# Fewer same-engine semaphore waits in the decay-exponent builder and the score-placement loop

A Trainium2 kernel in raw Bass, reviewed for correctness before it was run.

## The reference

~~~python
import math
import jax, jax.numpy as jnp
from jax import lax
import numpy as np
D_MODEL = 1024
BATCH = 1
SEQ = 128
DEPTH = 2
DEC_BATCH = 1
DEC_SEQ = 256
PAST_LEN = 128
GRID_W = 64
EPS = 1e-6
NEG_BIG = -1e30
ATTN_QBLK = 128
A_HEADS = 4
A_DIM = 32
ROPE_BASE = 10000.0
B_HEADS = 4
B_DK = 64
B_DV = 64
B_CHUNK = 32
C_HEADS = 4
C_DIM = 64
NA_WIN_H = 8
NA_WIN_W = 16
NA_QW = 16
NA_KW = NA_QW + NA_WIN_W
D_GROUPS = 4
D_GROUP_DIM = 64
A_W = A_HEADS * 2 * A_DIM
B_KW = B_HEADS * B_DK
B_VW = B_HEADS * B_DV
C_W = C_HEADS * C_DIM
D_W = D_GROUPS * D_GROUP_DIM
MIX_W = A_W + B_VW + C_W + D_W
PROJ_SPLITS = (A_W, A_W, A_W, B_KW, B_KW, B_KW, B_VW, B_VW, C_W, C_W, C_W, D_W)
PROJ_W = 3 * A_W + 3 * B_KW + 2 * B_VW + 3 * C_W + D_W
N_EXPERTS = 16
N_GROUPS = 4
TOP_K = 2
D_EXPERT = 512
kernel_name = "hybrid_dit_prefix_step"
def rmsnorm(x, g):
    xf = x.astype(jnp.float32)
    y = xf * lax.rsqrt(jnp.mean(xf * xf, axis=-1, keepdims=True) + EPS)
    return (y * g.astype(jnp.float32)).astype(x.dtype)
def split_heads(t, n, d):
    b, l, _ = t.shape
    return t.reshape(b, l, n, d).transpose(0, 2, 1, 3)
def merge_heads(t):
    b, h, l, d = t.shape
    return t.transpose(0, 2, 1, 3).reshape(b, l, h * d)
def axial_rope(t):
    l = t.shape[2]
    nf = A_DIM // 4
    freqs = ROPE_BASE ** (-jnp.arange(nf, dtype=jnp.float32) / nf)
    pos = jnp.arange(l)
    row = (pos // GRID_W).astype(jnp.float32)
    col = (pos % GRID_W).astype(jnp.float32)
    ang = jnp.concatenate([row[:, None] * freqs, col[:, None] * freqs], axis=-1)
    cos = jnp.cos(ang).astype(t.dtype)
    sin = jnp.sin(ang).astype(t.dtype)
    tp = t.reshape(t.shape[:-1] + (A_DIM // 2, 2))
    t0, t1 = tp[..., 0], tp[..., 1]
    out = jnp.stack([t0 * cos - t1 * sin, t0 * sin + t1 * cos], axis=-1)
    return out.reshape(t.shape)
def to_query_blocks(q):
    b, h, l, d = q.shape
    qb = min(ATTN_QBLK, l)
    return q.reshape(b, h, l // qb, qb, d).transpose(2, 0, 1, 3, 4)
def from_query_blocks(o):
    nb, b, h, qb, d = o.shape
    return o.transpose(1, 2, 0, 3, 4).reshape(b, h, nb * qb, d)
def diff_attention(q1, q2, k1, k2, v, lam):
    scale = A_DIM ** -0.5
    def one(qs):
        qa, qb = qs
        p1 = jax.nn.softmax(jnp.einsum("bhqd,bhkd->bhqk", qa, k1).astype(jnp.float32) * scale, axis=-1)
        p2 = jax.nn.softmax(jnp.einsum("bhqd,bhkd->bhqk", qb, k2).astype(jnp.float32) * scale, axis=-1)
        w = (p1 - lam * p2).astype(v.dtype)
        return jnp.einsum("bhqk,bhkv->bhqv", w, v)
    return from_query_blocks(lax.map(one, (to_query_blocks(q1), to_query_blocks(q2))))
def softmax_attention(q, k, v):
    scale = q.shape[-1] ** -0.5
    def one(qb):
        p = jax.nn.softmax(jnp.einsum("bhqd,bhkd->bhqk", qb, k).astype(jnp.float32) * scale, axis=-1)
        return jnp.einsum("bhqk,bhkv->bhqv", p.astype(v.dtype), v)
    return from_query_blocks(lax.map(one, to_query_blocks(q)))
def hgrn2_chunked(q, k, v, logf, s0):
    bsz, h, l, dk = q.shape
    dv = v.shape[-1]
    n = l // B_CHUNK
    r = lambda t: t.astype(jnp.float32).reshape(bsz, h, n, B_CHUNK, t.shape[-1])
    q, k, v, lf = r(q), r(k), r(v), r(logf)
    b = jnp.cumsum(lf, axis=3)
    b_last = b[:, :, :, -1:, :]
    causal = jnp.tril(jnp.ones((B_CHUNK, B_CHUNK), dtype=bool))[:, :, None]
    diff = b[:, :, :, :, None, :] - b[:, :, :, None, :, :]
    decay = jnp.where(causal, jnp.exp(jnp.where(causal, diff, 0.0)), 0.0)
    attn = jnp.einsum("bhntk,bhntsk,bhnsk->bhnts", q, decay, k)
    o_intra = jnp.einsum("bhnts,bhnsv->bhntv", attn, v)
    q_dec = q * jnp.exp(b)
    k_dec = k * jnp.exp(b_last - b)
    kv = jnp.einsum("bhnsk,bhnsv->nbhkv", k_dec, v)
    g = jnp.exp(b_last[:, :, :, 0, :]).transpose(2, 0, 1, 3)
    def step(s, xs):
        kv_n, g_n = xs
        return g_n[..., None] * s + kv_n, s
    s_final, s_prev = lax.scan(step, s0.astype(jnp.float32), (kv, g))
    o_inter = jnp.einsum("bhntk,nbhkv->bhntv", q_dec, s_prev)
    return (o_intra + o_inter).reshape(bsz, h, l, dv), s_final
def hgrn2_mixer(bq, bff, bfb, bv, bg, lb_f, lb_b, norm_g, s0_f, s0_b):
    bsz, l, _ = bq.shape
    q = split_heads(jax.nn.silu(bq.astype(jnp.float32)), B_HEADS, B_DK)
    v = split_heads(bv.astype(jnp.float32), B_HEADS, B_DV)
    def forget(z, lb):
        z = split_heads(z.astype(jnp.float32), B_HEADS, B_DK)
        lb = lb.astype(jnp.float32).reshape(B_HEADS, 1, B_DK)
        f = lb + (1.0 - lb) * jax.nn.sigmoid(z)
        i = (1.0 - lb) * jax.nn.sigmoid(-z)
        return jnp.log(f), i
    logf_f, k_f = forget(bff, lb_f)
    logf_b, k_b = forget(bfb, lb_b)
    o_f, s_f = hgrn2_chunked(q, k_f, v, logf_f, s0_f)
    flip = lambda t: jnp.flip(t, axis=2)
    o_b, s_b = hgrn2_chunked(flip(q), flip(k_b), flip(v), flip(logf_b), s0_b)
    o = rmsnorm(o_f + flip(o_b), norm_g)
    o = merge_heads(o) * jax.nn.silu(bg.astype(jnp.float32))
    return o.astype(bq.dtype), s_f, s_b
def na_latent(q, k, v, rpb, ctx_k, ctx_v):
    bsz, h, s, dh = q.shape
    rows = s // GRID_W
    wr = min(NA_WIN_H, rows)
    ncb = GRID_W // NA_QW
    r = np.arange(rows)
    row_idx = np.clip(r - wr // 2, 0, rows - wr)[:, None] + np.arange(wr)[None, :]
    nb = np.arange(ncb)
    col_idx = np.clip(nb * NA_QW - NA_WIN_W // 2, 0, GRID_W - NA_KW)[:, None] + np.arange(NA_KW)[None, :]
    qcol = nb[:, None] * NA_QW + np.arange(NA_QW)[None, :]
    cs = np.clip(qcol - NA_WIN_W // 2, 0, GRID_W - NA_WIN_W)
    valid = (col_idx[:, None, :] >= cs[:, :, None]) & (col_idx[:, None, :] < cs[:, :, None] + NA_WIN_W)
    dc_idx = np.clip(col_idx[:, None, :] - qcol[:, :, None] + NA_WIN_W - 1, 0, 2 * NA_WIN_W - 2)
    dr_idx = row_idx - r[:, None] + NA_WIN_H - 1
    bias = rpb.astype(jnp.float32)[:, dr_idx[:, None, None, :, None], dc_idx[None, :, :, None, :]]
    bias = jnp.where(valid[None, None, :, :, None, :], bias, NEG_BIG).reshape(h, rows, ncb, NA_QW, wr * NA_KW)
    kg = k.reshape(bsz, h, rows, GRID_W, dh)
    vg = v.reshape(bsz, h, rows, GRID_W, dh)
    ri = row_idx[:, None, :, None]
    ci = col_idx[None, :, None, :]
    kb = kg[:, :, ri, ci].reshape(bsz, h, rows, ncb, wr * NA_KW, dh)
    vb = vg[:, :, ri, ci].reshape(bsz, h, rows, ncb, wr * NA_KW, dh)
    qb = q.reshape(bsz, h, rows, ncb, NA_QW, dh)
    scale = dh ** -0.5
    s_loc = jnp.einsum("bhrnqd,bhrnkd->bhrnqk", qb, kb).astype(jnp.float32) * scale + bias
    s_ctx = jnp.einsum("bhrnqd,bhcd->bhrnqc", qb, ctx_k).astype(jnp.float32) * scale
    p = jax.nn.softmax(jnp.concatenate([s_loc, s_ctx], axis=-1), axis=-1).astype(v.dtype)
    nloc = wr * NA_KW
    o = jnp.einsum("bhrnqk,bhrnkd->bhrnqd", p[..., :nloc], vb) + jnp.einsum("bhrnqc,bhcd->bhrnqd", p[..., nloc:], ctx_v)
    return o.reshape(bsz, h, s, dh)
def fourier_mix(u):
    b, l, _ = u.shape
    uf = u.astype(jnp.float32).reshape(b, l, D_GROUPS, D_GROUP_DIM)
    y = jnp.fft.fftn(uf, axes=(1, 3), norm="ortho").real
    return y.reshape(b, l, D_W).astype(u.dtype)
def moe(h, router_w, router_b, w_gate, w_up, w_down):
    t = h.shape[0]
    per = N_EXPERTS // N_GROUPS
    scores = jax.nn.sigmoid((h @ router_w).astype(jnp.float32))
    sel = scores + router_b.astype(jnp.float32)
    group_score = jnp.sum(lax.top_k(sel.reshape(t, N_GROUPS, per), 2)[0], axis=-1)
    best = jnp.argmax(group_score, axis=-1)
    in_group = (jnp.arange(N_EXPERTS) // per)[None, :] == best[:, None]
    _, idx = lax.top_k(jnp.where(in_group, sel, NEG_BIG), TOP_K)
    w = jnp.take_along_axis(scores, idx, axis=-1)
    w = w / jnp.sum(w, axis=-1, keepdims=True)
    gates = jnp.sum(jax.nn.one_hot(idx, N_EXPERTS, dtype=jnp.float32) * w[..., None], axis=1)
    a = jnp.einsum("td,edf->tef", h, w_gate)
    u = jnp.einsum("td,edf->tef", h, w_up)
    z = jax.nn.silu(a) * u * gates[:, :, None].astype(h.dtype)
    return jnp.einsum("tef,efd->td", z, w_down)
def trunk_layer(x, mod, layer_idx, norm1_g, norm2_g, w_in, w_out, lam_qk, subln_g, lb_f, lb_b, hgrn_norm_g, rpb,
                router_w, router_b, w_gate, w_up, w_down, ctx):
    bsz, l, _ = x.shape
    latent = ctx is not None
    shift1, scale1, gate1, shift2, scale2, gate2 = jnp.split(mod, 6, axis=-1)
    h = rmsnorm(x, norm1_g) * (1 + scale1) + shift1
    offsets = [int(o) for o in np.cumsum(PROJ_SPLITS)[:-1]]
    aq, ak, av, bq, bff, bfb, bv, bg, cq, ck, cv, du = jnp.split(h @ w_in, offsets, axis=-1)
    aq = aq.reshape(bsz, l, A_HEADS, 2, A_DIM).transpose(0, 2, 3, 1, 4)
    ak = ak.reshape(bsz, l, A_HEADS, 2, A_DIM).transpose(0, 2, 3, 1, 4)
    q1, q2, k1, k2 = aq[:, :, 0], aq[:, :, 1], ak[:, :, 0], ak[:, :, 1]
    va = split_heads(av, A_HEADS, 2 * A_DIM)
    if latent:
        q1, q2, k1, k2 = axial_rope(q1), axial_rope(q2), axial_rope(k1), axial_rope(k2)
    ka = jnp.concatenate([k1, k2], axis=-1)
    if latent:
        ka_all = jnp.concatenate([ctx[0], ka], axis=2)
        va_all = jnp.concatenate([ctx[1], va], axis=2)
    else:
        ka_all, va_all = ka, va
    lam_init = 0.8 - 0.6 * math.exp(-0.3 * layer_idx)
    lq = lam_qk.astype(jnp.float32)
    lam = jnp.exp(jnp.sum(lq[0] * lq[1])) - jnp.exp(jnp.sum(lq[2] * lq[3])) + lam_init
    o_a = diff_attention(q1, q2, ka_all[..., :A_DIM], ka_all[..., A_DIM:], va_all, lam)
    o_a = merge_heads(rmsnorm(o_a, subln_g) * (1.0 - lam_init))
    if latent:
        s0_f, s0_b = ctx[4][:, 0], ctx[4][:, 1]
    else:
        s0_f = jnp.zeros((bsz, B_HEADS, B_DK, B_DV), jnp.float32)
        s0_b = s0_f
    o_b, s_f, s_b = hgrn2_mixer(bq, bff, bfb, bv, bg, lb_f, lb_b, hgrn_norm_g, s0_f, s0_b)
    qc, kc, vc = split_heads(cq, C_HEADS, C_DIM), split_heads(ck, C_HEADS, C_DIM), split_heads(cv, C_HEADS, C_DIM)
    if latent:
        o_c = na_latent(qc, kc, vc, rpb, ctx[2], ctx[3])
    else:
        o_c = softmax_attention(qc, kc, vc)
    o_d = fourier_mix(du)
    mixed = jnp.concatenate([o_a, o_b, merge_heads(o_c), o_d], axis=-1) @ w_out
    x = x + gate1 * mixed
    h2 = rmsnorm(x, norm2_g) * (1 + scale2) + shift2
    x = x + gate2 * moe(h2.reshape(bsz * l, -1), router_w, router_b, w_gate, w_up, w_down).reshape(bsz, l, -1)
    if latent:
        return x
    return x, (ka, va, kc, vc, jnp.stack([s_f, s_b], axis=1).astype(x.dtype))
def setup_inputs(seed: int = 0) -> dict:
    key = jax.random.key(seed)
    ks = jax.random.split(key, 26)
    f32 = jnp.float32
    nrm = lambda k, shape, s: jax.random.normal(k, shape, f32) * s
    return {
        "x_prompt": nrm(ks[0], (BATCH, SEQ, D_MODEL), 1.0),
        "x_sample": nrm(ks[1], (DEC_BATCH, DEC_SEQ, D_MODEL), 1.0),
        "cache_diff_k": nrm(ks[2], (DEC_BATCH, DEPTH, A_HEADS, PAST_LEN, 2 * A_DIM), 1.0),
        "cache_diff_v": nrm(ks[3], (DEC_BATCH, DEPTH, A_HEADS, PAST_LEN, 2 * A_DIM), 1.0),
        "cache_na_k": nrm(ks[4], (DEC_BATCH, DEPTH, C_HEADS, PAST_LEN, C_DIM), 1.0),
        "cache_na_v": nrm(ks[5], (DEC_BATCH, DEPTH, C_HEADS, PAST_LEN, C_DIM), 1.0),
        "state_hgrn": nrm(ks[6], (DEC_BATCH, DEPTH, 2, B_HEADS, B_DK, B_DV), 0.5),
        "c": nrm(ks[7], (DEC_BATCH, D_MODEL), 1.0),
        "c_ctx": nrm(ks[8], (D_MODEL,), 1.0),
        "norm1_g": 1.0 + nrm(ks[9], (DEPTH, D_MODEL), 0.05),
        "norm2_g": 1.0 + nrm(ks[10], (DEPTH, D_MODEL), 0.05),
        "ada_w": nrm(ks[11], (DEPTH, D_MODEL, 6 * D_MODEL), 0.5 * D_MODEL ** -0.5),
        "ada_b": nrm(ks[12], (DEPTH, 6 * D_MODEL), 0.02),
        "w_in": nrm(ks[13], (DEPTH, D_MODEL, PROJ_W), D_MODEL ** -0.5),
        "w_out": nrm(ks[14], (DEPTH, MIX_W, D_MODEL), MIX_W ** -0.5),
        "diff_lambda": nrm(ks[15], (DEPTH, 4, A_DIM), 0.1),
        "diff_subln_g": 1.0 + nrm(ks[16], (DEPTH, 2 * A_DIM), 0.05),
        "hgrn_lb_logits": nrm(ks[17], (DEPTH, 2, B_KW), 0.5),
        "hgrn_norm_g": 1.0 + nrm(ks[18], (DEPTH, B_DV), 0.05),
        "na_rpb": nrm(ks[19], (DEPTH, C_HEADS, 2 * NA_WIN_H - 1, 2 * NA_WIN_W - 1), 0.5),
        "router_w": nrm(ks[20], (D_MODEL, N_EXPERTS), D_MODEL ** -0.5),
        "router_b": nrm(ks[21], (N_EXPERTS,), 0.01),
        "moe_w_gate": nrm(ks[22], (DEPTH, N_EXPERTS, D_MODEL, D_EXPERT), D_MODEL ** -0.5),
        "moe_w_up": nrm(ks[23], (DEPTH, N_EXPERTS, D_MODEL, D_EXPERT), D_MODEL ** -0.5),
        "moe_w_down": nrm(ks[24], (DEPTH, N_EXPERTS, D_EXPERT, D_MODEL), D_EXPERT ** -0.5),
        "final_norm_g": 1.0 + nrm(ks[25], (D_MODEL,), 0.05),
    }
def reference(x_prompt, x_sample, cache_diff_k, cache_diff_v, cache_na_k, cache_na_v, state_hgrn, c, c_ctx,
              norm1_g, norm2_g, ada_w, ada_b, w_in, w_out, diff_lambda, diff_subln_g, hgrn_lb_logits, hgrn_norm_g,
              na_rpb, router_w, router_b, moe_w_gate, moe_w_up, moe_w_down, final_norm_g):
    lb_sm = jax.nn.softmax(hgrn_lb_logits.astype(jnp.float32), axis=0)
    lb_all = jnp.cumsum(lb_sm, axis=0) - lb_sm[0:1]
    xp, xs = x_prompt, x_sample
    dk_l, dv_l, nk_l, nv_l, hs_l = [], [], [], [], []
    for l in range(DEPTH):
        mod_ctx = (jax.nn.silu(c_ctx) @ ada_w[l] + ada_b[l])[None, None, :]
        mod_lat = (jax.nn.silu(c) @ ada_w[l] + ada_b[l])[:, None, :]
        shared = (norm1_g[l], norm2_g[l], w_in[l], w_out[l], diff_lambda[l], diff_subln_g[l], lb_all[l, 0],
                  lb_all[l, 1], hgrn_norm_g[l], na_rpb[l], router_w, router_b, moe_w_gate[l], moe_w_up[l],
                  moe_w_down[l])
        xp, (dk, dv, nk, nv, hs) = trunk_layer(xp, mod_ctx, l, *shared, None)
        dk_l.append(dk)
        dv_l.append(dv)
        nk_l.append(nk)
        nv_l.append(nv)
        hs_l.append(hs)
        xs = trunk_layer(xs, mod_lat, l, *shared,
                         (cache_diff_k[:, l], cache_diff_v[:, l], cache_na_k[:, l], cache_na_v[:, l], state_hgrn[:, l]))
    y_prompt = rmsnorm(xp, final_norm_g)
    y_sample = rmsnorm(xs, final_norm_g)
    new_diff_k = jnp.stack(dk_l, axis=1)
    new_diff_v = jnp.stack(dv_l, axis=1)
    new_na_k = jnp.stack(nk_l, axis=1)
    new_na_v = jnp.stack(nv_l, axis=1)
    new_state_hgrn = jnp.stack(hs_l, axis=1)
    return (y_prompt, y_sample, new_diff_k, new_diff_v, new_na_k, new_na_v, new_state_hgrn)
_drawn_inputs = setup_inputs
def setup_inputs(seed=0):
    import zlib
    import numpy as np
    out = dict(_drawn_inputs(seed))
    spreads = {}
    factors = {'state_hgrn': 8.0, 'hgrn_norm_g': 4.049}
    for name, (base, spread) in spreads.items():
        noise = np.random.default_rng([zlib.crc32(name.encode()), seed]).standard_normal(out[name].shape)
        drawn = base * np.exp(spread * noise) if base else spread * noise
        out[name] = __import__('jax').numpy.asarray(drawn.astype(out[name].dtype))
    for name, factor in factors.items():
        out[name] = (out[name] * factor).astype(out[name].dtype)
    return out
~~~

## The kernel before

This version passed the check below.

Parts that the change does not touch are left out, as marked.

~~~python
import math
from contextlib import ExitStack
import numpy as np
import concourse.bass as bass
from concourse import mybir
F32 = mybir.dt.float32
U32 = mybir.dt.uint32
ALU = mybir.AluOpType
ACT = mybir.ActivationFunctionType
AX = mybir.AxisListType.X
P = 128
D = 1024
KC = D // P
L = 2
NT = 3
T = NT * P
H = 4
HP = 2
GRID_W = 64
EPS = 1e-6
NE = 16
FE = 512
FC = FE // P
BANKS = 8
SLOTS = 4
ESLOTS = 6
BLK = 4096
LEVELS = [64, 32, 16, 8, 4, 2, 1]
NLEV = len(LEVELS)
GRAM = NLEV + 1
DCOLS = 2 * NLEV * P + 4 * P + 2
TINY = 2.0 ** -60
RPB_H, RPB_W = 15, 31
RPER = 2 * GRID_W - 1
ADA_FIRST = [0, 1, 2, 3]
ADA_REST = list(range(4, 12))
WIN_ORDER = [2, 0, 1, 3, 4, 5]
EXP_PER_BODY = 4
CAP = 96
MAXOV = 7
QT = 32
NOWHERE = 1 << 20
EMPTY = 1024
EJOBS = ["xt0", "xt1", "zt", "a", "dn0", "dn1", "u"]
NBODY = NE // EXP_PER_BODY
LATE = 2
HELD = [4, None]
BETWEEN = [[(l, j) for j in ADA_REST] for l in range(L)]
AHEAD = [[(l + 1, j) for j in ADA_FIRST if l + 1 < L] for l in range(L)]
PRE = [[("ada", 0, j) for j in ADA_FIRST if l == 0] + [("win", l, j) for j in WIN_ORDER] + [("ada", m, j) for m, j in BETWEEN[l]]
       + [("wout", l, j) for j in range(2)] + [("ada", m, j) for m, j in AHEAD[l]] for l in range(L)]
MIX_SLOTS = [[0, 1, 2, 3] + [0, 1, 2, 3, 0, 1] + [2, 0, 1, 2, 0, 1, 2, 0] + [1, 2] + [0, 1, 2, 0],
             [3, 1, 2, 0, 1, 2] + [0, 1, 2, 0, 1, 2, 0, 1] + [2, 0]]
EXPERT_SLOTS = [[3, 4, 5, 1, 2, 0], [3, 4, 5, 1, 2, 0]]
assert all(len(a) == len(b) for a, b in zip(PRE, MIX_SLOTS))
SLOT_OF, NTH, BEFORE, LAST_IN = {}, {}, {}, {}
# ... lines 57 to 60 left out
MOD_ORDER = [(0, j) for j in ADA_FIRST] + [blk for l in range(L) for blk in BETWEEN[l] + AHEAD[l]]
MOD_BANK = 7
assert all(j % 4 == n % 4 for n, (_, j) in enumerate(MOD_ORDER))
assert 3 * NE % ESLOTS == 0 and 3 * EXP_PER_BODY % ESLOTS == 0
ISSUE = []
# ... lines 66 to 71 left out
UNITS = [(t, hp) for t in range(NT) for hp in range(HP)]
ATT = [(m, t, h) for m in "AC" for t in range(NT) for h in range(H)]
NUNIT = len(UNITS)
FIRST_C = NT * H
PER_UNIT = 4
DENSE = {(0, 0): [("cq", 0)], (0, 2): [("cq", 1)], (1, 0): [("ck", 0)], (1, 2): [("ck", 1)], (2, 0): [("cvdu", 0)],
# ... lines 78 to 80 left out
NORM_A = FIRST_C + 4
WO_ORDER = [0, 1, 4, 5, 6, 7, 2, 3]
AQ, AK, AV, BV, BG, CV, DU = 0, 256, 512, 768, 1024, 1280, 1536
PTOK = 1792
# ... lines 85 to 146 left out
def hybrid_step(nc, x_prompt, x_sample, cache_diff_k, cache_diff_v, cache_na_k, cache_na_v, state_hgrn, ada_w, ada_b,
# ... lines 148 to 151 left out
    with ExitStack() as ctx:
        def sb(name, shape, dt=F32):
            return ctx.enter_context(nc.sbuf_tensor(name, shape, dt))
        def sem(name):
            return ctx.enter_context(nc.semaphore(name))
# ... lines 157 to 182 left out
        ps = ctx.enter_context(nc.psum_tensor("ps", [P, BANKS, 512], F32))
        def carve(buf, at, *shape):
            names = "abcde"[:len(shape)]
            v = buf[:, at:at + int(np.prod(shape))]
            if len(shape) == 1:
                return v
            return v.rearrange(f"p ({' '.join(names)}) -> p {' '.join(names)}", **dict(zip(names, shape)))
        def strided(v, offset, *dims):
            return bass.AP(v.tensor, v.offset + offset, [list(v.ap[0])] + [list(d) for d in dims])
        hT = carve(extra[:, 1, :], 0, KC, T)
# ... lines 193 to 226 left out
        Z = carve(dbuf, 0, 2, HP, T)
        E = carve(dbuf, 2 * HP * T, 2, HP, T)
        F = carve(dbuf, 4 * HP * T, 2, HP, T)
# ... lines 230 to 301 left out
        eqv, oh1, oh2, rest, slotc = (rtr(NT * 4, 4) for _ in range(5))
        both, tmp3 = strided(oh1, 0, [NT * NE, 2], [NE, NT], [1, NE]), rtr(2, NT, NE)
        slotf = rtr(NT, 2)
        place6, kept = rtr(2 * NT), rtr(2 * NT)
# ... lines 306 to 331 left out
        table = nc.dram_tensor("slot_table", (NE * T, 4), U32, kind="Internal").ap()
        hrow = nc.dram_tensor("hidden_rows", (T, D), F32, kind="Internal").ap()
        yrow = nc.dram_tensor("expert_rows", (2 * T, D), F32, kind="Internal").ap()
        skew = nc.dram_tensor("skew_rows", (L * H * RPB_H, GRID_W, RPER), F32, kind="Internal").ap()
        d_cache, d_state, d_bias, d_fin = (sem(n) for n in ("cache_landed", "state_landed", "bias_landed", "final_gain_landed"))
        ch_dve, ch_act, ch_pool = (sem(n) for n in ("vector_step", "scalar_step", "pool_step"))
        s_expc, s_sc, s_lbl, s_lbe = (sem(n) for n in ("exp_c_ready", "silu_c_ready", "init_exponents_ready", "init_exps_ready"))
        s_ss, s_xn = (sem(n) for n in ("sumsq_ready", "xnorm_ready"))
# ... lines 340 to 355 left out
        def place_of(job):
            return ps[:, bank(job)[0], :]
        def ready(eng, job, i=0):
            b, nth = bank(job, i)
            eng.wait_ge(full[b], nth)
            return ps[:, b, :]
        def moved(eng, job, i=0):
            b, nth = bank(job, i)
            eng.wait_ge(free[b], nth)
        def release(eng, ins, job, i=0):
            b, nth = bank(job, i)
            ins.then_inc(free[b], 1)
            eng.wait_ge(free[b], nth)
        last_job = {}
        for l in range(L):
            for j, job in zip(WIN_ORDER, [("z", l, 1, 1), ("aqk", l, 2), ("av", l, 2), ("bvg", l, 2), ("ck", l, 1), ("cvdu", l, 2)]):
                last_job[("win", l, j)] = job
            for j in range(2):
                last_job[("wout", l, j)] = ("wo", l, j, NT - 1)
        def block_read(sp, blk):
            if blk[0] == "ada":
                sp.wait_ge(s_rows, MOD_ORDER.index(blk[1:]) + 1)
            elif blk[0] == "expert":
                kind, e = queued(blk[2])
                ready(sp, (kind, blk[1]), e)
            else:
                ready(sp, last_job[blk])
        def queued(q):
            if q < 2:
                return ("a", "u")[q], 0
            if q == 3 * NE - 1:
                return "dn1", NE - 1
            e, kind = divmod(q + 1, 3)
            return ("a", "u", "dn1")[kind], e - (kind == 2)
        def queue_place(kind, e):
            return next(q for q in range(3 * NE) if queued(q) == (kind, e))
        def exponents(eng, step, l, u):
            t, hp = UNITS[u]
            c2, out = C2[:, hp, t, :], dec[u % 2]
            for n, m in enumerate(LEVELS):
                M, nb = 2 * m, P // (2 * m)
                ref = strided(c2, m, [129, 2], [M, nb], [0, m])
                right, left = (strided(c2, 1 + o_, [P, 2], [M, nb], [1, m]) for o_ in (m, 0))
                step(eng.tensor_tensor(strided(out, n * 2 * P + P + m, [-P, 2], [M, nb], [1, m]), right, ref, ALU.subtract))
                step(eng.tensor_tensor(strided(out, n * 2 * P, [P, 2], [M, nb], [1, m]), ref, left, ALU.subtract))
            at = NLEV * 2 * P
            step(eng.tensor_copy(out[:, at:at + P], c2[:, 1:129]))
            step(eng.tensor_copy(out[:, at + 3 * P:at + 4 * P], c2[:, 129:257]))
            step(eng.tensor_scalar(out[:, at + P:at + 2 * P], c2[:, 129:257], -1.0, c2[:, 257:258], ALU.mult, ALU.add))
            step(eng.tensor_scalar(out[:, at + 2 * P:at + 3 * P], c2[:, 1:129], -1.0, c2[:, 128:129], ALU.mult, ALU.add))
            eng.tensor_copy(out[:, at + 4 * P:at + 4 * P + 2], strided(c2, 128, [129, 2])).then_inc(s_diff, 1)
            eng.wait_ge(s_diff, l * len(UNITS) + u + 1)
        def gate_of(e):
            at = slice(e, e + 1) if isinstance(e, int) else bass.ds(e, 1)
            return lst[:, at, 2].bitcast(F32)
        def stored(eng, l, i, c):
            n = 16 * ((NE - LATE) // 2 * l + c // 2)
            if isinstance(i, int):
                if n + 16 * (EXP_PER_BODY // 2) * i > 0:
                    eng.wait_ge(d_sc[c % 2], n + 16 * (EXP_PER_BODY // 2) * i)
            else:
                eng.wait_ge(d_sc[c % 2], i * (16 * (EXP_PER_BODY // 2)) + n)
        block = ctx.enter_context(nc.Block())
        @block.sync
        def _(sp):
            sp.dma_start(par[:, :], params).then_inc(d_par, 16)
            def overflow_weights(l):
                o_ = ov[l]
                sp.wait_ge(s_nov, l + 1)
                n_ov = sp.value_load(ovt[0:1, 0:1], min_val=0, max_val=MAXOV)
                with sp.If(n_ov > 0):
                    for q in range(3, ESLOTS):
                        blk = ("expert", l, q)
                        sp.wait_ge(landed[SLOT_OF[blk]], 16 * NTH[blk])
# ... lines 430 to 471 left out
                                     src.rearrange("(k p) n -> p k n", p=P)).then_inc(landed[n], 16)
                moved(sp, ("lst", l))
                sp.wait_ge(s_late, l + 1)
                for s in range(2):
                    for b in range(2):
                        moved(sp, ("gbc", l, 1, s, b))
                for b in range(2):
                    sp.wait_ge(d_sc[b], 16 * ((NE - LATE) // 2) * (l + 1))
                for t in range(NT):
                    for k in range(2):
                        sp.dma_start(yr[k][:, t, :], yrow.rearrange("(t p k) d -> t k p d", t=NT, k=2)[t, k]).then_inc(d_yr[t], 16)
            for t in range(NT):
                sp.wait_ge(s_y, t + 1)
                sp.dma_start(y_sample[0, (t - 1) * P:t * P] if t else y_prompt[0], xn[:, t, :]).then_inc(d_y, 16)
            sp.wait_ge(d_y, 16 * NT)
            sp.wait_ge(d_out, 16 * 3 * L)
            sp.wait_ge(d_nk, 16 * L)
        @block.gpsimd
        def _(pool):
            n_pool = [0]
            def step(ins):
                n_pool[0] += 1
                ins.then_inc(ch_pool, 1)
                pool.wait_ge(ch_pool, n_pool[0])
            pool.dma_start(const[:, :], consts).then_inc(d_const, 16)
            pool.dma_start(mflat[:, 0:L * 128], diff_lambda.rearrange('l a d -> (l a d)').partition_broadcast(P)).then_inc(d_row, 16)
            pool.dma_start(gsub[:, 0, :, :], diff_subln_g.partition_broadcast(P)).then_inc(d_row, 16)
            pool.dma_start(gsub[:, 1, :, :], hgrn_norm_g.partition_broadcast(P)).then_inc(d_row, 16)
            step(pool.memset(wrt[:, :, :], 0.0))
            step(pool.memset(S0[:, :, :, :], 0.0))
            pool.dma_start(wrt[:, :, 0:NE], router_w.rearrange("(k p) n -> p k n", p=P)).then_inc(d_row, 16)
            pool.dma_start(rbias[:, :], router_b.partition_broadcast(P)).then_inc(d_row, 16)
            pool.wait_ge(landed[SLOTS - 1], 16)
            pool.dma_start(mk[:, :, :], masks.rearrange("p (g n) -> p g n", g=GRAM)).then_inc(d_tabs, 16)
            pool.dma_start(pay[:, :, :, :], slots0[:, 4 * NE * NT:].rearrange("p (t k w) -> p t k w", t=NT, k=2)).then_inc(d_tabs, 16)
            for l in range(L):
                if l:
                    moved(pool, ("ao", l - 1, len(ATT) - 1))
                for n, src in enumerate((cache_diff_k, cache_diff_v, cache_na_k, cache_na_v)):
                    pool.dma_start(cachek[:, n, :, :], src[0, l].rearrange("h p d -> p h d")).then_inc(d_cache, 16)
                for hp in range(HP):
                    for d in range(2):
                        for h2 in range(2):
                            r = slice(64 * h2, 64 * h2 + 64)
                            pool.dma_start(S0[r, hp, d, r], state_hgrn[0, l, d, 2 * hp + h2]).then_inc(d_state, 16)
                def later_exponents(u):
                    ready(pool, ("gram", l, u - 2, 1, 1))
                    exponents(pool, step, l, u)
                for t in range(NT):
                    moved(pool, ("aqk", l, t))
                if l:
                    pool.wait_ge(d_st, 16 * HP * 2 * l)
                    pool.wait_ge(d_out, 16 * 3 * l)
                qk = tok[:, 1:3, 0:512]
                for t in range(2):
                    v = qk[:, t, :].rearrange("p (g r) -> p g r", r=32)
                    pr = qk[:, t, :].rearrange("p (g r two) -> p g r two", r=16, two=2)
                    rr = rtmp[:, :].rearrange("p (g r two) -> p g r two", r=16, two=2)
                    sn = ropes[:, t, :].unsqueeze(1).broadcast_to([P, 16, 16])
                    step(pool.tensor_tensor(rr[:, :, :, 0], pr[:, :, :, 1], sn, ALU.mult))
                    step(pool.tensor_tensor(rr[:, :, :, 1], pr[:, :, :, 0], sn, ALU.mult))
                    step(pool.tensor_tensor(v, v, ropec[:, t, :].unsqueeze(1).broadcast_to([P, 16, 32]), ALU.mult))
                    step(pool.tensor_tensor(pr[:, :, :, 0], pr[:, :, :, 0], rr[:, :, :, 0], ALU.subtract))
                    step(pool.tensor_tensor(pr[:, :, :, 1], pr[:, :, :, 1], rr[:, :, :, 1], ALU.add))
                pool.engine_nop().then_inc(s_rope, 1)
                if l == 0:
                    for rows_, src in ((yrow[0:2 * P], x_prompt[0]), (yrow[2 * P:2 * T], x_sample[0])):
                        pool.dma_start(rows_.rearrange("(p k) d -> p k d", k=2),
                                       src.unsqueeze(1).broadcast_to([src.shape[0], 2, D])).then_inc(d_init, 16)
                    pool.dma_start(skew, rpb_pad.unsqueeze(1).broadcast_to([L * H * RPB_H, GRID_W, RPER])).then_inc(d_skew, 16)
                for t in range(NT):
                    moved(pool, ("av", l, t))
# ... lines 544 to 551 left out
                for h in range(H):
                    for qt in range(2):
                        for r2 in range(2):
                            at = ((l * H + h) * RPB_H + 7 - 2 * qt - r2) * GRID_W * RPER + GRID_W - 1
                            src = bass.AP(skew.tensor, skew.offset + at, [[RPER - 1, GRID_W], [GRID_W * RPER, 4], [1, GRID_W]])
                            pool.dma_start(bias[64 * r2:64 * r2 + 64, h, qt, :, :], src).then_inc(d_bias, 16)
                pool.wait_ge(d_const, 16)
# ... lines 559 to 640 left out
        def _(act):
            n_act = [0]
            def step(ins):
                n_act[0] += 1
                ins.then_inc(ch_act, 1)
                act.wait_ge(ch_act, n_act[0])
            def apart(ins):
                n_act[0] += 1
                ins.then_inc(ch_act, 1)
            def settled():
                act.wait_ge(ch_act, n_act[0])
            def squares_of(n, t):
# ... lines 653 to 675 left out
            def modulate(l):
                act.wait_ge(s_mod, 2 * l + 1)
                for k in range(1, KC, 2):
                    job = ("hT", 2 * l, k)
                    p = ready(act, job)
                    for s, (a, b) in enumerate(((0, P), (P, T))):
                        if s == 1:
                            settled()
                        ins = act.activation(hT[:, k, a:b], p[:, a:b], ACT.Identity, scale=A1[:, 0, k, s:s + 1], bias=modv[:, l, k, s:s + 1])
                        if s == 0:
                            apart(ins)
                    release(act, ins, job)
            def modulate_tile(l, t):
# ... lines 689 to 691 left out
                for n in range(4):
                    k = 4 + n
                    if n == 3:
                        settled()
                    ins = act.activation(h2T[:, k, t * P:(t + 1) * P], p[:, n * P:(n + 1) * P], ACT.Identity, scale=A1[:, 1, k, s:s + 1],
                                         bias=modv[:, l, 3 * KC + k, s:s + 1])
                    if n < 3:
                        apart(ins)
                release(act, ins, job)
            def hidden_rows(l, t):
# ... lines 702 to 711 left out
            for l in range(L):
# ... lines 713 to 841 left out
                act.wait_ge(s_lst, 2 * l + 2)
                def turned_out(e, at):
                    p = ready(act, ("xt1", l), e)
                    release(act, act.activation(hTg[:, at, 4:8, :].rearrange("p a b -> p (a b)"), p[:, 0:4 * CAP], ACT.Copy), ("xt1", l), e)
                def expert(i, es, first=False, last=False, next_=True):
                    e = i * EXP_PER_BODY + es
# ... lines 848 to 897 left out
        def _(dve):
            n_dve = [0]
            def step(ins):
                n_dve[0] += 1
                ins.then_inc(ch_dve, 1)
                dve.wait_ge(ch_dve, n_dve[0])
            def apart(ins):
                n_dve[0] += 1
                ins.then_inc(ch_dve, 1)
            def settled():
                dve.wait_ge(ch_dve, n_dve[0])
            def root(c0, c1):
# ... lines 910 to 944 left out
            def modulate(l):
                for k in range(0, KC, 2):
                    job = ("hT", 2 * l, k)
                    p = ready(dve, job)
                    for s, (a, b) in enumerate(((0, P), (P, T))):
                        if s == 1:
                            settled()
                        ins = dve.tensor_scalar(hT[:, k, a:b], p[:, a:b], A1[:, 0, k, s:s + 1], modv[:, l, k, s:s + 1], ALU.mult, ALU.add)
                        if s == 0:
                            apart(ins)
                    release(dve, ins, job)
            def modulate_tile(l, t):
                job, s = ("h2", l, t, 0), min(t, 1)
                p = ready(dve, job)
                for k in range(4):
                    if k == 3:
                        settled()
                    ins = dve.tensor_scalar(h2T[:, k, t * P:(t + 1) * P], p[:, k * P:(k + 1) * P], A1[:, 1, k, s:s + 1],
                                            modv[:, l, 3 * KC + k, s:s + 1], ALU.mult, ALU.add)
                    if k < 3:
                        apart(ins)
                release(dve, ins, job)
            def gated(l, b, t):
# ... lines 968 to 977 left out
            def operands(l, u, levels):
                t, hp = UNITS[u]
                d_, q0, k0 = dec[u % 2], qT[:, hp, t * P:(t + 1) * P], kT[:, 0, hp, t * P:(t + 1) * P]
                if 0 in levels:
                    dve.wait_ge(s_dec, l * len(UNITS) + u + 1)
                    queries = strided(d_, P, [2 * P, NLEV], [1, P])
                    apart(dve.tensor_tensor(queries, queries, q0.unsqueeze(1).broadcast_to([P, NLEV, P]), ALU.mult))
                for n in levels:
                    m = LEVELS[n]
                    M, nb, base = 2 * m, P // (2 * m), n * 2 * P
                    o_ = strided(d_, base, [m, 2], [M, nb], [1, m])
                    apart(dve.tensor_tensor(o_, o_, strided(k0, 0, [HP * T + m, 2], [M, nb], [1, m]), ALU.mult))
                if NLEV - 1 not in levels:
                    return
                at = NLEV * 2 * P
                if t:
                    apart(dve.tensor_tensor(qdec[:, t - 1, hp, :, :], strided(d_, at, [P, 2], [1, P]),
                                           q0.unsqueeze(1).broadcast_to([P, 2, P]), ALU.mult))
                kk = strided(d_, at + 2 * P, [P, 2], [1, P])
                apart(dve.tensor_tensor(kk, kk, strided(k0, 0, [HP * T, 2], [1, P]), ALU.mult))
                apart(dve.tensor_copy(gdec[:, u, :], d_[:, at + 4 * P:at + 4 * P + 2]))
                settled()
                dve.tensor_tensor(d_[:, at:at + P], k0, kT[:, 1, hp, t * P:(t + 1) * P], ALU.add).then_inc(s_X, 1)
                dve.wait_ge(s_X, l * len(UNITS) + u + 1)
            def placed_scores(l, u, g):
                for h2 in range(2):
                    job = ("gram", l, u, h2, g)
                    p = ready(dve, job)
                    n = min(4, GRAM - 4 * g)
                    for k in range(n):
                        if 4 * g + k == 0:
                            ins = dve.tensor_copy(attT[:, 2 * u + h2, :], p[:, 0:P])
                        else:
                            ins = dve.copy_predicated(attT[:, 2 * u + h2, :], mk[:, 4 * g + k, :].bitcast(mybir.dt.uint16),
                                                      p[:, k * P:(k + 1) * P])
                        if k < n - 1:
                            step(ins)
                    release(dve, ins, job)
            def states(l, u):
                t, hp = UNITS[u]
                job = ("kv", l, u)
                p = ready(dve, job)
                if t:
                    dve.wait_ge(d_state, 16 * 8 * (l + 1))
                for h2 in range(2):
                    r = slice(64 * h2, 64 * h2 + 64)
                    if t == 0:
                        ins = dve.tensor_copy(stout[r, hp, :, :], p[r, 0:2 * P].rearrange("p (d c) -> p d c", d=2)[:, :, 64 * h2:64 * h2 + 64])
                    else:
                        ins = dve.scalar_tensor_tensor(out=S1[r, hp, t - 1, r], in0=S0[r, hp, t - 1, r],
                                                       scalar=gdec[r, u, t - 1:t], in1=p[r, 64 * h2:64 * h2 + 64],
                                                       op0=ALU.mult, op1=ALU.add)
                    if h2 == 0:
                        apart(ins)
                        settled()
                release(dve, ins, job)
            step(dve.memset(scp[:, :, :], 0.0))
            step(dve.memset(S1[:, :, :, :], 0.0))
            dve.wait_ge(s_expc, 1)
            step(dve.tensor_scalar(e1, e1, 1.0, None, ALU.add))
            step(dve.reciprocal(e1, e1))
# ... lines 1039 to 1041 left out
            for l in range(L):
# ... lines 1043 to 1048 left out
                if l == 0:
                    dve.wait_ge(d_row, 16 * 5)
                    step(dve.tensor_tensor(lbm, par_lb[:, 0, :], par_lb[:, 1, :], ALU.max))
                    step(dve.tensor_tensor(lbe, par_lb, lbm.unsqueeze(1).broadcast_to([P, L, 4]), ALU.subtract))
                    step(dve.tensor_tensor(lamt[:, :, 0::2, :], lamt[:, :, 0::2, :], lamt[:, :, 1::2, :], ALU.mult))
                    dve.tensor_reduce(lm2, lamt[:, :, 0::2, :], AX, ALU.add).then_inc(s_lbl, 1)
# ... lines 1055 to 1057 left out
                    step(dve.tensor_tensor(lbe, lbe, lbm.unsqueeze(1).broadcast_to([P, L, 4]), ALU.mult))
                    step(dve.tensor_tensor(lbt[:, 0, :], lbe[:, 0, :], lbe[:, 0, :], ALU.subtract))
                    step(dve.tensor_tensor(lbt[:, 1, :], lbt[:, 0, :], lbe[:, 1, :], ALU.add))
                    step(dve.tensor_scalar(omlb, lbt, -1.0, 1.0, ALU.mult, ALU.add))
                    for m in range(L):
                        lam_init = 0.8 - 0.6 * math.exp(-0.3 * m)
                        step(dve.tensor_tensor(lam[:, m:m + 1], lme[:, m, 1:2], lme[:, m, 0:1], ALU.subtract))
                        step(dve.tensor_scalar(lam[:, m:m + 1], lam[:, m:m + 1], -lam_init, None, ALU.add))
                        step(dve.tensor_scalar(gsub[:, 0, m, :], gsub[:, 0, m, :], 1.0 - lam_init, None, ALU.mult))
# ... lines 1067 to 1073 left out
                for d in range(2):
                    for hp in range(HP):
                        w = 2 * d + hp
                        apart(dve.tensor_scalar(F[:, d, hp, :], Z[:, d, hp, :], omlb[:, l, w:w + 1], lbt[:, l, w:w + 1], ALU.mult, ALU.add))
                        apart(dve.scalar_tensor_tensor(out=kT[:, d, hp, :], in0=E[:, d, hp, :], scalar=omlb[:, l, w:w + 1],
                                                      in1=Z[:, d, hp, :], op0=ALU.mult, op1=ALU.mult))
                settled()
                dve.tensor_scalar(F, F, TINY, None, ALU.max).then_inc(s_f, 1)
                step(dve.memset(strided(C2[:, 0, 0, :], 0, [129, 2 * HP * NT]), 0.0))
                dve.wait_ge(s_lf, l + 1)
                for hp in range(HP):
                    for t in range(NT):
                        for d in range(2):
                            apart(dve.tensor_tensor_scan(C2[:, hp, t, d * 129 + 1:d * 129 + 129], ones, F[:, d, hp, t * P:(t + 1) * P],
                                                        0.0, ALU.mult, ALU.add))
                settled()
                n_clat = {i: n + 1 for n, i in enumerate(i for i, (m, t, h) in enumerate(ATT) if m == "C" and t)}
                def attend(i):
                    if i < len(ATT):
# ... lines 1093 to 1105 left out
                        else:
                            nm = 2 if m == "A" else 1
                            scale = 32 ** -0.5 if m == "A" else 64 ** -0.5
                            for mp in range(nm):
                                p = ready(dve, ("sc", l, i, mp))
                                apart(dve.tensor_reduce(mx[:, i % 2, mp:mp + 1], p[:, 0:nk], AX, ALU.max))
                            settled()
                            dve.tensor_scalar(nmx[:, i % 2, 0:nm], mx[:, i % 2, 0:nm], -scale, None, ALU.mult).then_inc(s_mx, 1)
                    if 1 <= i <= len(ATT):
# ... lines 1115 to 1122 left out
                        if m == "A":
                            step(dve.reciprocal(rsum[:, j % 4, :], sums[:, j % 2, :]))
                            step(dve.tensor_scalar(rneg[:, j % 2, :], sums[:, j % 2, 0:1], rsum[:, j % 4, 1:2], lam[:, l:l + 1], ALU.mult, ALU.mult))
                            dve.scalar_tensor_tensor(out=prob[:, j % 2, 0, 0:nk], in0=prob[:, j % 2, 1, 0:nk], scalar=rneg[:, j % 2, :],
                                                     in1=prob[:, j % 2, 0, 0:nk], op0=ALU.mult, op1=ALU.add).then_inc(s_w, 1)
                        else:
                            dve.reciprocal(rsum[:, j % 4, 0:1], sums[:, j % 2, 0:1]).then_inc(s_w, 1)
                        dve.wait_ge(s_w, l * len(ATT) + j + 1)
                    if i == NORM_A:
                        head_means(0)
                    if i == NORM_A + 3:
                        head_rstd(0)
                def head_means(n):
                    c = slice(12 * n, 12 * n + 12)
                    dve.wait_ge(s_sq, 2 * l + n + 1)
                    step(dve.tensor_reduce(ss[:, c], squares.rearrange("p t (h c) -> p (t h) c", h=H), AX, ALU.add))
                    dve.tensor_scalar(ms[:, c], ss[:, c], 1.0 / 64, EPS, ALU.mult, ALU.add).then_inc(s_pss, 1)
                def head_rstd(n):
                    dve.wait_ge(s_pss, 2 * l + n + 1)
                    dve.wait_ge(s_psd, 2 * l + n + 1)
                    root(12 * n, 12 * n + 12)
                    dve.engine_nop().then_inc(s_rstd, 1)
                dve.wait_ge(d_tabs, 32)
                for u in range(2):
                    exponents(dve, step, l, u)
                operands(l, 0, range(NLEV))
                for u in range(NUNIT):
                    for g in range(PER_UNIT):
                        if g == 0:
                            placed_scores(l, u, 0)
                        if g == 1:
                            states(l, u)
                        if g == 2:
                            placed_scores(l, u, 1)
                        if g == 3 and u + 1 < NUNIT:
                            operands(l, u + 1, range(4, NLEV))
                        attend(PER_UNIT * u + g)
                        if g == 2 and u + 1 < NUNIT:
                            operands(l, u + 1, range(4))
                        for what in DENSE.get((u, g), []):
                            if what[0] == "mod":
                                modulation(group(*BETWEEN[l][what[1] - 1]))
                for i in range(PER_UNIT * NUNIT, len(ATT) + 3):
                    attend(i)
                gate_diagonals(l, 0)
                head_means(1)
                head_rstd(1)
                for c in (0, 4):
                    p = ready(dve, ("mT", l, c))
# ... lines 1172 to 1218 left out
                first_max(g4, gsc.rearrange("p (t g) -> p t g", g=4), gm, NT)
                v = strided(oh1, 0, [NT * NE, 2], [4, NT * 4], [1, 4])
                step(dve.tensor_tensor(v, v, strided(g4, 0, [0, 2], [1, NT * 4], [0, 4]), ALU.mult))
                picks = [oh.rearrange("p (t g) e -> p t (g e)", g=4) for oh in (oh1, oh2)]
                dve.tensor_tensor(selm, picks[0], picks[1], ALU.add).then_inc(s_sel, 1)
# ... lines 1224 to 1227 left out
                step(dve.tensor_tensor(gates, gates, den.unsqueeze(2).broadcast_to([P, NT, NE]), ALU.mult))
                step(dve.tensor_tensor(record[:, :, 0:2, :], strided(oh1, 0, [NE, 2 * NT], [0, 2], [1, NE]),
                                       known.unsqueeze(3).broadcast_to([P, 2 * NT, 2, NE]), ALU.mult))
                step(dve.tensor_tensor(strided(record, 2 * NE, [3 * NE * NT, 2], [3 * NE, NT], [1, NE]), both,
                                       gates.unsqueeze(1).broadcast_to([P, 2, NT, NE]), ALU.mult))
                p = ready(dve, ("pos", l))
# ... lines 1234 to 1253 left out
                dve.engine_nop().then_inc(s_lst, 1)
                def turned_out(e, at):
                    p = ready(dve, ("xt0", l), e)
                    release(dve, dve.tensor_copy(hTg[:, at, 0:4, :].rearrange("p a b -> p (a b)"), p[:, 0:4 * CAP]), ("xt0", l), e)
                def expert(i, es, first=False, last=False, next_=True):
                    e = i * EXP_PER_BODY + es
# ... lines 1260 to 1280 left out
                with dve.If(n_ov > 0):
# ... lines 1282 to 1287 left out
                    own(dve.tensor_reduce(payf[:, :, :, 2].rearrange("p t k -> p k t"),
                                           strided(record, 2 * NE, [3 * NE * NT, 2], [3 * NE, NT], [1, NE]), AX, ALU.add))
                    own(dve.tensor_tensor(tmp3, both, posn.unsqueeze(1).broadcast_to([P, 2, NT, NE]), ALU.mult))
                    own(dve.tensor_reduce(slotf.rearrange("p t k -> p k t"), tmp3, AX, ALU.add))
                    dve.tensor_copy(slotu[:, :, :], slotf).then_inc(o_["slots_ready"], 1)
                    own(dve.tensor_tensor(pexc, pin, novv, ALU.subtract))
                    rb = ridx.unsqueeze(2).broadcast_to([P, MAXOV, NE])
                    def over_experts(v):
# ... lines 1296 to 1300 left out
                    own(dve.tensor_reduce(oeid, mat2, AX, ALU.add))
                    own(dve.tensor_tensor(mat2, rb, over_experts(pexc), ALU.subtract))
                    own(dve.tensor_scalar(mat2, mat2, float(CAP), float(CAP), ALU.mult, ALU.add))
                    own(dve.tensor_tensor(mat2, mat2, over_experts(erow), ALU.add))
# ... lines 1305 to 1328 left out
                if AHEAD[l]:
                    modulation(group(*AHEAD[l][-1]))
                step(dve.tensor_tensor(kept, strided(oh1, NE - 2, [NE, 2 * NT]), strided(oh1, NE - 1, [NE, 2 * NT]), ALU.add))
                step(dve.scalar_tensor_tensor(out=kept, in0=place6, scalar=float(CAP), in1=kept, op0=ALU.is_lt, op1=ALU.mult))
                dve.tensor_scalar(kept, kept, -1.0, 1.0, ALU.mult, ALU.add).then_inc(s_late, 1)
# ... lines 1334 to 1372 left out
        def _(pe):
# ... lines 1374 to 1429 left out
            for l in range(L):
# ... lines 1431 to 1531 left out
                def grams(u, g):
                    t, hp = UNITS[u]
                    d_, at = dec[u % 2], NLEV * 2 * P
                    halves = [(("gram", l, u, h2, g), slice(64 * h2, 64 * h2 + 64)) for h2 in range(2)]
                    banks = [begin(pe, job) for job, _ in halves]
                    for k in range(4 * g, min(4 * g + 4, GRAM)):
                        last = []
                        for p, (_, r) in zip(banks, halves):
                            if k < NLEV:
                                a, b = (d_[r, (2 * k + side) * P:(2 * k + side + 1) * P] for side in range(2))
                            else:
                                a, b = d_[r, at:at + P], qT[r, hp, t * P:(t + 1) * P]
                            last.append(pe.matmul(p[:, (k % 4) * P:(k % 4 + 1) * P], a, b, start=True, stop=True))
                    for ins, (job, _) in zip(last, halves):
                        fill(ins, job)
                def decayed_keys(u):
                    dirs = (0, 1) if UNITS[u][0] == 0 else (UNITS[u][0] - 1,)
                    pe.wait_ge(s_X, l * NUNIT + u + 1)
                    at = NLEV * 2 * P
                    transposes(("kd", l, u), [dec[u % 2][:, at + (2 + d) * P:at + (3 + d) * P] for d in dirs])
                def key_values(u):
# ... lines 1553 to 1818 left out
def constants():
# ... lines 1820 to 1841 left out
    parts.append(np.tile(np.array([4.0, 3.0, 2.0, 1.0]), (P, 1)))
    parts.append(np.triu(np.ones((P, P)), 1))
    parts += [np.tile(v.astype(np.float64), (P, 1)) for v in (np.arange(NE), np.arange(NE) * T, np.arange(MAXOV))]
    parts.append((np.arange(P)[:, None] % 32 == np.arange(NE)[None]).astype(np.float64))
    parts.append(np.full((P, 1), EPS))
    parts.append(np.tile(np.arange(P, dtype=np.float64), (P, 1)))
# ... lines 1848 to 1850 left out
def slot_words():
    empty = np.tile(np.array([0, NOWHERE, 0, 0], np.uint32), (P, NE * T // P))
# ... lines 1853 to 1864 left out
def kernel(**inputs):
# ... lines 1866 to 1887 left out
    args = {n: nc.dram_tensor(n, v.shape, mybir.dt.from_np(v.dtype), kind="ExternalInput").ap() for n, v in arrays.items()}
    shapes = {"y_prompt": (1, P, D), "y_sample": (1, 2 * P, D), "new_diff_k": (1, L, H, P, 64), "new_diff_v": (1, L, H, P, 64),
              "new_na_k": (1, L, H, P, 64), "new_na_v": (1, L, H, P, 64), "new_state": (1, L, 2, H, 64, 64)}
    outs = [nc.dram_tensor(n, s, F32, kind="ExternalOutput").ap() for n, s in shapes.items()]
# ... lines 1892 to 1895 left out
~~~

## The change

The change shortens two instruction chains by no longer waiting after every instruction. `exponents`, run on the vector engine for the first two units and on GpSimd for the rest, now issues its 18 differences and copies with `apart` and waits once through `settled()` before its signalling copy. GpSimd gets its own `apart` and `settled` for this. `placed_scores` likewise issues the copy and the predicated copies of a bank back to back, and waits once before the last one, which hands the PSUM bank back.

~~~diff
--- before.py
+++ after.py
@@ -388,22 +388,23 @@
             e, kind = divmod(q + 1, 3)
             return ("a", "u", "dn1")[kind], e - (kind == 2)
         def queue_place(kind, e):
             return next(q for q in range(3 * NE) if queued(q) == (kind, e))
-        def exponents(eng, step, l, u):
+        def exponents(eng, apart, settled, l, u):
             t, hp = UNITS[u]
             c2, out = C2[:, hp, t, :], dec[u % 2]
             for n, m in enumerate(LEVELS):
                 M, nb = 2 * m, P // (2 * m)
                 ref = strided(c2, m, [129, 2], [M, nb], [0, m])
                 right, left = (strided(c2, 1 + o_, [P, 2], [M, nb], [1, m]) for o_ in (m, 0))
-                step(eng.tensor_tensor(strided(out, n * 2 * P + P + m, [-P, 2], [M, nb], [1, m]), right, ref, ALU.subtract))
-                step(eng.tensor_tensor(strided(out, n * 2 * P, [P, 2], [M, nb], [1, m]), ref, left, ALU.subtract))
+                apart(eng.tensor_tensor(strided(out, n * 2 * P + P + m, [-P, 2], [M, nb], [1, m]), right, ref, ALU.subtract))
+                apart(eng.tensor_tensor(strided(out, n * 2 * P, [P, 2], [M, nb], [1, m]), ref, left, ALU.subtract))
             at = NLEV * 2 * P
-            step(eng.tensor_copy(out[:, at:at + P], c2[:, 1:129]))
-            step(eng.tensor_copy(out[:, at + 3 * P:at + 4 * P], c2[:, 129:257]))
-            step(eng.tensor_scalar(out[:, at + P:at + 2 * P], c2[:, 129:257], -1.0, c2[:, 257:258], ALU.mult, ALU.add))
-            step(eng.tensor_scalar(out[:, at + 2 * P:at + 3 * P], c2[:, 1:129], -1.0, c2[:, 128:129], ALU.mult, ALU.add))
+            apart(eng.tensor_copy(out[:, at:at + P], c2[:, 1:129]))
+            apart(eng.tensor_copy(out[:, at + 3 * P:at + 4 * P], c2[:, 129:257]))
+            apart(eng.tensor_scalar(out[:, at + P:at + 2 * P], c2[:, 129:257], -1.0, c2[:, 257:258], ALU.mult, ALU.add))
+            apart(eng.tensor_scalar(out[:, at + 2 * P:at + 3 * P], c2[:, 1:129], -1.0, c2[:, 128:129], ALU.mult, ALU.add))
+            settled()
             eng.tensor_copy(out[:, at + 4 * P:at + 4 * P + 2], strided(c2, 128, [129, 2])).then_inc(s_diff, 1)
             eng.wait_ge(s_diff, l * len(UNITS) + u + 1)
         def gate_of(e):
             at = slice(e, e + 1) if isinstance(e, int) else bass.ds(e, 1)
@@ -492,8 +493,13 @@
             def step(ins):
                 n_pool[0] += 1
                 ins.then_inc(ch_pool, 1)
                 pool.wait_ge(ch_pool, n_pool[0])
+            def apart(ins):
+                n_pool[0] += 1
+                ins.then_inc(ch_pool, 1)
+            def settled():
+                pool.wait_ge(ch_pool, n_pool[0])
             pool.dma_start(const[:, :], consts).then_inc(d_const, 16)
             pool.dma_start(mflat[:, 0:L * 128], diff_lambda.rearrange('l a d -> (l a d)').partition_broadcast(P)).then_inc(d_row, 16)
             pool.dma_start(gsub[:, 0, :, :], diff_subln_g.partition_broadcast(P)).then_inc(d_row, 16)
             pool.dma_start(gsub[:, 1, :, :], hgrn_norm_g.partition_broadcast(P)).then_inc(d_row, 16)
@@ -515,9 +521,9 @@
                             r = slice(64 * h2, 64 * h2 + 64)
                             pool.dma_start(S0[r, hp, d, r], state_hgrn[0, l, d, 2 * hp + h2]).then_inc(d_state, 16)
                 def later_exponents(u):
                     ready(pool, ("gram", l, u - 2, 1, 1))
-                    exponents(pool, step, l, u)
+                    exponents(pool, apart, settled, l, u)
                 for t in range(NT):
                     moved(pool, ("aqk", l, t))
                 if l:
                     pool.wait_ge(d_st, 16 * HP * 2 * l)
@@ -1010,9 +1016,11 @@
                         else:
                             ins = dve.copy_predicated(attT[:, 2 * u + h2, :], mk[:, 4 * g + k, :].bitcast(mybir.dt.uint16),
                                                       p[:, k * P:(k + 1) * P])
                         if k < n - 1:
-                            step(ins)
+                            apart(ins)
+                        if k == n - 2:
+                            settled()
                     release(dve, ins, job)
             def states(l, u):
                 t, hp = UNITS[u]
                 job = ("kv", l, u)
@@ -1143,9 +1151,9 @@
                     root(12 * n, 12 * n + 12)
                     dve.engine_nop().then_inc(s_rstd, 1)
                 dve.wait_ge(d_tabs, 32)
                 for u in range(2):
-                    exponents(dve, step, l, u)
+                    exponents(dve, apart, settled, l, u)
                 operands(l, 0, range(NLEV))
                 for u in range(NUNIT):
                     for g in range(PER_UNIT):
                         if g == 0:
~~~

## The check

The check is the build for the chip, then a run in the instruction-level simulator with its race detector on. The run must end, and the outputs must be finite and agree with the reference within bounds. The ways it can end:

A. it passes
B. a data race: two accesses to the same memory (SBUF, PSUM or DRAM) that nothing orders, a PSUM bank conflict among them
C. a semaphore race: a wait that different increments can meet, or an increment or clear that is not ordered with a wait and can change what the wait sees
D. deadlock or hang: instructions wait on each other for ever, whether the build finds the cycle, the simulator stops, or the run times out
E. NaN or inf turns up in an output or on the way
F. wrong values: finite, but they differ from the reference by more than the check allows
G. a read of memory that was never written or still holds another tile's data, or an access out of bounds
H. the build refuses the kernel: no space, an operand or instruction that the hardware rules do not allow, or a check of the builder such as low-precision accumulation
I. the chip stops the program with an error

## The review, before the run

**Score placement (highest risk).** `GRAM` is 8, so `n = min(4, GRAM - 4 * g)` is 4 for both values of `g`. The order per `h2` is now: k=0 `apart`, k=1 `apart`, k=2 `apart` then `settled()`, then k=3 with `release`.

The destination does not depend on `k`. Every instruction writes `attT[:, 2 * u + h2, :]`, the same 128×128 block. With g=0, k=0 is `tensor_copy` over the whole block. k=1 and k=2 are `copy_predicated` onto the same block, and `apart` only increments `ch_dve`.

Nothing therefore makes k=1 wait for k=0, or k=2 for k=1. The old `step(ins)` supplied exactly those two waits. Only k=3 is still ordered behind the rest. With g=1 the first three predicated copies overlap in the same way.

The masks may select different elements among the levels, but the k=0 copy writes every element, so k=0 and k=1 really do overlap. An order detector that goes by access patterns sees full overlap for every pair.

Could queue order on one engine be enough? VectorE is a strict FIFO, so the values would probably land in order. The Trainium skill's page "VectorE: DVE Perf Modes" says the drain between instructions is not a data-visibility fence. It measures this for read-after-write and is silent on write-after-write.

The kernel itself gives a hint. `modulate` and `modulate_tile` call `settled()` before the last instruction, although their outputs are disjoint. Every other visible use of `apart` has disjoint outputs. This is the first to put it on overlapping writes.

**PSUM bank handed back.** `settled()` after k=2 covers the reads of k=0..2, and `release` carries k=3. PE cannot refill the bank early. Safe.

**Exponents, output overlap.** For level `n`, the first instruction writes offsets `n*2P + P + m` and `n*2P + m` plus `M*j + [0,m)`, the right halves of both blocks. The second writes `n*2P` and `n*2P + P` plus the same, the left halves. They are disjoint.

The tail writes `at`, `at+3P`, `at+P`, `at+2P` and finally `at+4P`, each its own range. All inputs come from `C2`, which nothing here writes. No instruction reads `out`. Safe without waits between them.

**Exponents, completion.** `settled()` waits for the whole `ch_dve` or `ch_pool` total. The last copy then increments `s_diff`, so `s_diff` covers all 19 instructions. The count stays one per unit and matches `l * len(UNITS) + u + 1`.

**Reuse of `dec[u % 2]`.** `ready(pool, ("gram", l, u - 2, 1, 1))` still precedes the first write on GpSimd, and the vector calls are at the same place in the code. Unchanged.

**GpSimd counters.** `apart` and `step` share `n_pool`, and each wait needs every increment issued so far on a semaphore that this stream raises itself. No wait can be met by a different subset. The eight cores may drift within the run of 18, but no instruction reads another's output.

**Deadlock.** Waits are only removed or merged, and every wait target is an increment already issued by the same engine. None found.

**Shapes, dtypes, uninitialised reads, numerics.** Operands and arithmetic are unchanged. The k=0 copy still initialises `attT` ahead of the predicated copies in program order.

**Least trusted place.** `apart(ins)` in `placed_scores`, first at l=0, u=0, h2=0, g=0 between k=0 and k=1. If the detector accepts same-engine write-after-write by queue order, the version passes.

Chances: A 30%, B 64%, C 1%, D 1%, E 0.5%, F 2%, G 0.5%, H 0.5%, I 0.5%.

Forecast: B.

## The result

The version failed with a data race.

~~~text
RaceCondition: Single-core race (core 0)
WRITE(attT) without proper synchronization with prior op WRITE(attT) which is DVE instruction #128, but this WRITE is only synchronized with DVE instructions through #127.
Prior Instruction I-3283 : DVE TensorCopy wait:S[bank1_filled]>=5 out=[dt.float32@attT_set:[[1536, 128], [1, 128]]] in=[dt.float32@ps_set+512:[[4096, 128], [1, 128]]]  update:S[vector_step]++1
Current Instruction I-3284 : DVE CopyPredicated out=[dt.float32@attT_set:[[1536, 128], [1, 128]]] in=[dt.uint16@mk_set+128:[[1024, 128], [1, 128]], dt.float32@ps_set+640:[[4096, 128], [1, 128]]]  update:S[vector_step]++1
~~~

## The repair

A later version passed the same check. Against the failing version:

~~~diff
--- before.py
+++ after.py
@@ -1000,33 +1000,34 @@
                     apart(dve.tensor_tensor(qdec[:, t - 1, hp, :, :], strided(d_, at, [P, 2], [1, P]),
                                            q0.unsqueeze(1).broadcast_to([P, 2, P]), ALU.mult))
                 kk = strided(d_, at + 2 * P, [P, 2], [1, P])
                 apart(dve.tensor_tensor(kk, kk, strided(k0, 0, [HP * T, 2], [1, P]), ALU.mult))
                 apart(dve.tensor_copy(gdec[:, u, :], d_[:, at + 4 * P:at + 4 * P + 2]))
                 settled()
                 dve.tensor_tensor(d_[:, at:at + P], k0, kT[:, 1, hp, t * P:(t + 1) * P], ALU.add).then_inc(s_X, 1)
                 dve.wait_ge(s_X, l * len(UNITS) + u + 1)
             def placed_scores(l, u, g):
-                for h2 in range(2):
-                    job = ("gram", l, u, h2, g)
-                    p = ready(dve, job)
-                    n = min(4, GRAM - 4 * g)
-                    for k in range(n):
+                jobs = [("gram", l, u, h2, g) for h2 in range(2)]
+                banks = [ready(dve, job) for job in jobs]
+                n = min(4, GRAM - 4 * g)
+                for k in range(n):
+                    for h2 in range(2):
+                        if k:
+                            dve.wait_ge(ch_dve, n_dve[0] - (0 if h2 and k == n - 1 else 1))
+                        to, p = attT[:, 2 * u + h2, :], banks[h2][:, k * P:(k + 1) * P]
                         if 4 * g + k == 0:
-                            ins = dve.tensor_copy(attT[:, 2 * u + h2, :], p[:, 0:P])
+                            ins = dve.tensor_copy(to, p)
                         else:
-                            ins = dve.copy_predicated(attT[:, 2 * u + h2, :], mk[:, 4 * g + k, :].bitcast(mybir.dt.uint16),
-                                                      p[:, k * P:(k + 1) * P])
+                            ins = dve.copy_predicated(to, mk[:, 4 * g + k, :].bitcast(mybir.dt.uint16), p)
                         if k < n - 1:
                             apart(ins)
-                        if k == n - 2:
-                            settled()
-                    release(dve, ins, job)
+                        else:
+                            release(dve, ins, jobs[h2])
             def states(l, u):
                 t, hp = UNITS[u]
                 job = ("kv", l, u)
                 p = ready(dve, job)
                 if t:
                     dve.wait_ge(d_state, 16 * 8 * (l + 1))
                 for h2 in range(2):
                     r = slice(64 * h2, 64 * h2 + 64)
                     if t == 0:
~~~

## Why

The fault is in `placed_scores`. All instructions for one `(u, h2)` write the same block, `attT[:, 2 * u + h2, :]`. The `step(ins)` that made each one wait for the one before was replaced by `apart(ins)`, which only increments `ch_dve`. `if k == n - 2: settled()` puts a single wait ahead of the last instruction.

`GRAM` is 8, so `n` is 4 and the waits between k=0 and k=1 and between k=1 and k=2 are gone.

The message identifies the first pair:

- The prior instruction is a TensorCopy reading `ps_set+512`, the first 128 columns of bank 1. Only `4 * g + k == 0` issues a `tensor_copy` here.
- The current instruction is a CopyPredicated reading `mk_set+128`, which is `mk[:, 1, :]`, and `ps_set+640`, which is 512 + 128. That makes it g=0, k=1.
- Both write `attT_set` at offset 0 with 128 columns, so `2 * u + h2` is 0, giving u=0 and h2=0. Layer 0 runs first and has the same code, so the trip is l=0.

The CopyPredicated carries no wait. The detector therefore knows it to be ordered only behind DVE instructions "through #127", while the copy is #128. The output pattern of k=1 covers the same 128 partitions and 128 columns as that of k=0, and nothing makes k=1 wait for that write. Issue order on one engine did not count as ordering.

The same gap exists between k=1 and k=2, for g=1, and for every later unit. The run stopped at the first pair, so those were not reported.

In the repair, the deciding line is `dve.wait_ge(ch_dve, n_dve[0] - (0 if h2 and k == n - 1 else 1))`, together with the exchanged loops. Let `n_dve` be N on entry. The two k=0 instructions bring it to N+1 and N+2.

- k=1, h2=0 waits for N+1, its own half's k=0. The count becomes N+3.
- k=1, h2=1 waits for N+2, its own half's k=0. The count becomes N+4.
- k=2 waits for N+3 and then N+4, the k=1 of each half. The count becomes N+6.
- k=3, h2=0 waits for N+5, its k=2. It ends in `release`, which leaves `n_dve` unchanged.
- k=3, h2=1 therefore subtracts 0 and waits for N+6, its k=2. Subtracting 1 would name N+5, the k=2 of the other half.

Every overlapping write thus waits for its predecessor, and each `release` follows a wait covering the earlier reads of its bank. The waits rely on increments by one engine arriving in program order; given that, this is a real ordering, which cures the race and does not merely silence the check. The passing run shows that the detector accepts this.

Interleaving the two halves is not needed for correctness: it lets one half's instruction run between two dependent ones of the other. Taking both banks first through `banks` follows from that. Renaming the slices to `to` and `p` has no bearing on the fault.

The repair leaves `exponents` and GpSimd's `apart` and `settled` as the change made them, and that version passed. That part of the change was not at fault. Putting back `step(ins)` in `placed_scores` alone, with the new `exponents`, is the smallest edit the evidence supports. It is not run in that combination, though the version before passed with it.

The evidence does not settle whether the simulated values would have been wrong, because the run stopped at the race.

## On a chip

Nothing shown settles whether a chip would give wrong scores. The Trainium skill's page "VectorE: DVE Perf Modes" measures stale data for a read-after-write between neighbouring vector instructions with no semaphore; this message concerns two writes, which that page does not measure. The engine's strict FIFO order makes correct values plausible but is not shown to guarantee them.

## The review in hindsight

The review was right and named the failing pair exactly: `apart(ins)` in `placed_scores`, at l=0, u=0, h2=0, g=0, between k=0 and k=1.

The deciding step was to ask whether the destination depends on `k`: "The destination does not depend on `k`." From there it followed that one `settled()` after k=2 could not replace three waits. It then compared this with the other visible uses of `apart`, which write disjoint ranges, worked out the output offsets in `exponents`, and so separated the harmless half of the change in `exponents` from the harmful one. The passing repair, which keeps `exponents` unchanged, confirms that division.

Its remaining doubt, whether the detector accepts same-engine write-after-write by queue order, was stated openly as the condition for a pass. The message answers it: it does not. No real flaw stands out.

## What to carry to other kernels

When a wait after every instruction is replaced by one wait at the end of a run, list the output range of each instruction in that run. Check whether any two of these ranges overlap, and whether any instruction in the run reads what another in it writes; on VectorE repeated writes to one block, such as a copy followed by predicated copies, are such an overlap and keep a wait or an explicit drain between them. The race detector here did not take one engine's queue order as ordering between two writes. The passing repair interleaves two independent chains and makes each instruction wait for its own predecessor; what time this saves was not measured. In such a scheme, check that the counts hold, since they rely on increments by one engine arriving in program order, and recount the offset where an instruction signals a different semaphore.
